# A change to a kernel

A Trainium2 kernel in Tile for eight cores. Each change is traced through the code before it is run; then its result is given, and at the end why.

## The inputs

From the reference program:

~~~python
D_MODEL = 1024
BATCH = 1
SEQ = 512
DEPTH = 1
N_HEADS = 8
HEAD_DIM = 64
ATTN_WIDTH = N_HEADS * HEAD_DIM
MOBA_BLOCK = 256
MOBA_TOPK = 3
Q_CHUNK = 128
SSM_GROUP = 16
SSM_GROUPS = 32
SSM_WIDTH = SSM_GROUP * SSM_GROUPS
SSM_STATE = 64
DT_MIN = 1e-3
DT_MAX = 1e-1
D_FF = 2816
EPS = 1e-6
IN_WIDTH = 3 * ATTN_WIDTH + SSM_WIDTH + 2 * D_MODEL
SPLIT_POINTS = (ATTN_WIDTH, 2 * ATTN_WIDTH, 3 * ATTN_WIDTH, 3 * ATTN_WIDTH + SSM_WIDTH,
                3 * ATTN_WIDTH + SSM_WIDTH + D_MODEL)
kernel_name = "hybrid_moba_s5_macaron"
_drawn_inputs = setup_float32
def setup_float32(seed: int = 0) -> dict:
    key = jax.random.key(0)
    ks = jax.random.split(key, 32)
    L = DEPTH
    f32 = jnp.float32
    def w(k, shape, fan_in):
        return jax.random.normal(k, shape, f32) * fan_in ** -0.5
    def gain(k, shape):
        return 1.0 + 0.02 * jax.random.normal(k, shape, f32)
    n = jnp.arange(SSM_STATE, dtype=f32)
    lam_re = -0.5 + 0.01 * jax.random.normal(ks[10], (L, SSM_GROUPS, SSM_STATE), f32)
    lam_im = math.pi * n + 0.01 * jax.random.normal(ks[11], (L, SSM_GROUPS, SSM_STATE), f32)
    log_dt = jax.random.uniform(ks[12], (L, SSM_GROUPS), f32, math.log(DT_MIN), math.log(DT_MAX))
    return {
        "x": jax.random.normal(ks[0], (BATCH, SEQ, D_MODEL), f32),
        "ffn1_norm": gain(ks[1], (L, D_MODEL)),
        "ffn1_w_gate": w(ks[2], (L, D_MODEL, D_FF), D_MODEL),
        "ffn1_w_up": w(ks[3], (L, D_MODEL, D_FF), D_MODEL),
        "ffn1_w_down": w(ks[4], (L, D_FF, D_MODEL), D_FF),
        "mix_norm": gain(ks[5], (L, D_MODEL)),
        "w_in": w(ks[6], (L, D_MODEL, IN_WIDTH), D_MODEL),
        "w_attn_up": w(ks[7], (L, ATTN_WIDTH, D_MODEL), ATTN_WIDTH),
        "ssm_lambda_re": lam_re,
        "ssm_lambda_im": lam_im,
        "ssm_log_dt": log_dt,
        "ssm_b_re": w(ks[13], (L, SSM_GROUPS, SSM_STATE, SSM_GROUP), 2 * SSM_GROUP),
        "ssm_b_im": w(ks[14], (L, SSM_GROUPS, SSM_STATE, SSM_GROUP), 2 * SSM_GROUP),
        "ssm_c_re": w(ks[15], (L, SSM_GROUPS, SSM_GROUP, SSM_STATE), 2 * SSM_STATE),
        "ssm_c_im": w(ks[16], (L, SSM_GROUPS, SSM_GROUP, SSM_STATE), 2 * SSM_STATE),
        "ssm_d": jax.random.normal(ks[17], (L, SSM_WIDTH), f32),
        "w_ssm_glu": w(ks[18], (L, SSM_WIDTH, 2 * D_MODEL), SSM_WIDTH),
        "w_out": w(ks[19], (L, D_MODEL, D_MODEL), D_MODEL),
        "ffn2_norm": gain(ks[20], (L, D_MODEL)),
        "ffn2_w_gate": w(ks[21], (L, D_MODEL, D_FF), D_MODEL),
        "ffn2_w_up": w(ks[22], (L, D_MODEL, D_FF), D_MODEL),
        "ffn2_w_down": w(ks[23], (L, D_FF, D_MODEL), D_FF),
        "final_norm": gain(ks[24], (D_MODEL,)),
    }
def setup_float32(seed=0):
    import zlib
    import numpy as np
    out = dict(_drawn_inputs(seed))
    spreads = {}
    factors = {'ffn1_norm': 6.06,
     'mix_norm': 8.0,
     'ssm_lambda_re': 64.0,
     'ssm_lambda_im': 42.76,
     'ssm_log_dt': 44.16,
     'ssm_b_re': 61.216,
     'ssm_b_im': 62.296,
     'ssm_c_re': 60.176,
     'ssm_c_im': 61.352,
     'ffn2_norm': 7.618,
     'final_norm': 8.142}
    for name, (base, spread) in spreads.items():
        noise = np.random.default_rng([zlib.crc32(name.encode()), seed]).standard_normal(out[name].shape)
        drawn = base * np.exp(spread * noise) if base else spread * noise
        out[name] = __import__('jax').numpy.asarray(drawn.astype(out[name].dtype))
    for name, factor in factors.items():
        out[name] = (out[name] * factor).astype(out[name].dtype)
    return out
def setup_inputs():
    return {k: jnp.asarray(v).astype(jnp.bfloat16) for k, v in setup_float32(0).items()}
~~~

## The kernel

This version passes the check below. Parts that the changes do not touch are left out, as marked.

~~~python
import math
import numpy as np
import ml_dtypes
import concourse.bass as bass
from concourse import mybir
from concourse.libnrt import CoreAddress, get_dma_mask_from_physical, logical_to_physical_core_id
ACT = mybir.ActivationFunctionType
ALU = mybir.AluOpType
AX = mybir.AxisListType
BF = mybir.dt.bfloat16
F32 = mybir.dt.float32
FH = mybir.dt.float16
XS = 1.0 / 16.0
AS = 1.0 / 32.0
GROUPS = [list(range(8))]
ALL8 = ("core_a", "core_b", "hbm")
EPS = 1e-6
FT = (128, 128, 96)
FO = (0, 128, 256)
PB = (0, 1, 6, 7)
def input_shard_spec():
    return {
# ... lines 23 to 37 left out
def kernel(tc, ins, outs):
    nc = tc.nc
    out = outs[0]
    pid = nc.sync.partition_id()
    ident_np = np.eye(128, dtype=np.float32)
    mask_np = np.where(np.arange(128)[None, :] <= np.arange(128)[:, None], 0.0, -1e30)
# ... lines 44 to 53 left out
    for h in range(8):
# ... lines 55 to 57 left out
        kb[h, 2:] = 1.0
    kb_d = nc.inline_tensor(kb.astype(np.float16), name="kb_tab")
    with tc.tile_pool(name="wp", bufs=1) as wp, tc.tile_pool(name="sp", bufs=1) as sp, tc.tile_pool(
        name="wk", bufs=2
    ) as wk, tc.tile_pool(name="ps", bufs=1, space=bass.MemoryType.PSUM) as pp, tc.manual_schedule(
        engines={mybir.EngineType.PE, mybir.EngineType.DVE, mybir.EngineType.Activation, mybir.EngineType.SP}
    ):
        turn = [0, 0]
        def bank(n, shape, dtype=F32):
            return pp.tile(shape, dtype, name=f"bk{n}", tag=f"bk{n}")
        def psum(shape, dtype=F32):
            turn[0] += 1
            return bank((turn[0] - 1) % 6, shape, dtype)
        def psum2(shape, dtype=F32):
            turn[1] += 1
            return bank(6 + (turn[1] - 1) % 2, shape, dtype)
        I32 = mybir.dt.int32
        def rsqrt(o, v, shape, name):
            b = wk.tile(shape, I32, name=name + "b")
            yield nc.vector.tensor_scalar(b[:], v.bitcast(I32), 1, None, op0=ALU.logical_shift_right)
            yield nc.vector.tensor_scalar(o.bitcast(I32), b[:], -1.0, 1597463007.0, op0=ALU.mult, op1=ALU.add)
            a = wk.tile(shape, F32, name=name + "a")
            for _ in range(2):
                yield nc.vector.tensor_tensor(a[:], o, o, op=ALU.mult)
                yield nc.vector.scalar_tensor_tensor(a[:], a[:], -0.5, v, op0=ALU.mult, op1=ALU.mult)
                yield nc.vector.scalar_tensor_tensor(o, a[:], 1.5, o, op0=ALU.add, op1=ALU.mult)
        def interleave(*chains):
            live = [iter(c) for c in chains]
            while live:
                for c in list(live):
                    if next(c, live) is live:
                        live.remove(c)
        gn1_row = sp.tile([8, 128], BF, name="gn1_row")
        nc.scalar.dma_start(out=gn1_row[:], in_=ins["ffn1_norm"][0, :].rearrange("(k p) -> k p", p=128))
        zero = sp.tile([128, 512], BF, name="zero")
        nc.vector.memset(zero[:], 0.0)
        def keep_clock(n, ps_):
            for _ in range(n):
                nc.tensor.matmul(ps_[:], zero[:, 0:128], zero[:], start=True, stop=True)
        psz = psum([128, 512])
        keep_clock(5, psz)
        ident_t = sp.tile([128, 128], BF, name="ident_t")
# ... lines 100 to 105 left out
        xr = sp.tile([128, 4, 1024], BF, name="xr", tag="t0")
        wg1 = wp.tile([128, 8, 352], BF, name="wg1", tag="wgt")
        wu1 = wp.tile([128, 8, 352], BF, name="wu1", tag="wut")
        g1v = ins["ffn1_w_gate"][0].rearrange("(k p) f -> p k f", p=128)
        u1v = ins["ffn1_w_up"][0].rearrange("(k p) f -> p k f", p=128)
        for q in range(4):
            nc.sync.dma_start(
                out=xr[:, :, q * 256:(q + 1) * 256],
                in_=ins["x"][0, :, q * 256:(q + 1) * 256].rearrange("(t p) d -> p t d", p=128),
            )
            nc.sync.dma_start(out=wg1[:, 2 * q:2 * q + 2, :], in_=g1v[:, 2 * q:2 * q + 2, :])
            nc.sync.dma_start(out=wu1[:, 2 * q:2 * q + 2, :], in_=u1v[:, 2 * q:2 * q + 2, :])
        cf = sp.tile([128, 329], F32, name="cf")
        nc.sync.dma_start(out=cf[:], in_=cf_d[:, :])
        cbf = sp.tile([128, 384], BF, name="cbf")
        nc.sync.dma_start(out=cbf[:], in_=cbf_d[:, :])
        xo = sp.tile([64, 1024], BF, name="xo")
        nc.sync.dma_start(out=xo[:], in_=ins["x"][0, bass.ds(pid * 64, 64), :])
        wd1 = wp.tile([128, 3, 1024], BF, name="wd1")
        nc.sync.dma_start(out=wd1[:, 0:2, :], in_=ins["ffn1_w_down"][0, 0:256, :].rearrange("(k p) d -> p k d", p=128))
        nc.sync.dma_start(out=wd1[0:96, 2, :], in_=ins["ffn1_w_down"][0, 256:352, :])
        lam = sp.tile([128, 2, 3], BF, name="lam")
        ldv = ins["ssm_log_dt"][0].rearrange("(a b) -> b a", b=2)
# ... lines 129 to 138 left out
        gn_row = sp.tile([16, 128], BF, name="gn_row")
        for i, n in enumerate(("mix_norm", "ffn2_norm")):
            nc.sync.dma_start(out=gn_row[i * 8:(i + 1) * 8, :], in_=ins[n][0, :].rearrange("(k p) -> k p", p=128))
        warm = sp.tile([1, 8], F32, name="warm")
        nc.vector.memset(warm[:], 0.0)
        def act_table(func):
            nc.scalar.activation(out=warm[:], in_=warm[:], func=func)
        act_table(ACT.Exp)
        bld = sp.tile([128, 2, 2, 16], BF, name="bld")
        for i, n in enumerate(("ssm_b_re", "ssm_b_im")):
            nc.gpsimd.dma_start(out=bld[:, i, :, :], in_=ins[n][0].rearrange("(a b) p h -> (b p) a h", b=2))
        cld = sp.tile([32, 2, 128], BF, name="cld")
# ... lines 151 to 156 left out
        dld = sp.tile([128, 4], BF, name="dld")
# ... lines 158 to 160 left out
        wi = wp.tile([128, 8, 512], BF, name="wi")
        wiv = ins["w_in"][0].rearrange("(k p) f -> p k f", p=128)
        for i in range(4):
            nc.sync.dma_start(out=wi[:, :, i * 64:(i + 1) * 64], in_=wiv[:, :, bass.ds(pid * 64 + i * 512, 64)])
        for i in range(2):
            nc.sync.dma_start(
                out=wi[:, :, 256 + i * 128:384 + i * 128], in_=wiv[:, :, bass.ds(pid * 128 + 2048 + i * 1024, 128)]
            )
        qa = sp.tile([66, 512], FH, name="qa")
        ka = sp.tile([66, 512], FH, name="ka")
        nc.sync.dma_start(out=ka[64:66, :], in_=kb_d[bass.ds(pid, 1), 0:2, :].rearrange("o r s -> (o r) s"))
        nc.sync.dma_start(out=qa[64:66, :], in_=kb_d[0, 2:4, :])
        wau = wp.tile([128, 4, 1024], BF, name="wau")
        wgl = wp.tile([128, 4, 2048], BF, name="wgl")
        v4 = ins["w_attn_up"][0].rearrange("(r b p) f -> r b p f", b=4, p=16)
        for b in range(4):
            nc.sync.dma_start(out=wau[:, b, :], in_=v4[:, b])
        g4 = ins["w_ssm_glu"][0].rearrange("(r b p) f -> r b p f", b=4, p=16)
        for b in range(2):
            nc.sync.dma_start(out=wgl[:, b, :], in_=g4[:, b])
        wo = wp.tile([128, 8, 1024], BF, name="wo")
        wg2 = wp.tile([128, 8, 352], BF, name="wg2", tag="wgt")
        wu2 = wp.tile([128, 8, 352], BF, name="wu2", tag="wut")
        wd2 = wp.tile([128, 3, 1024], BF, name="wd2")
        identh = sp.tile([128, 128], FH, name="identh")
        nc.vector.tensor_copy(identh[:], ident)
        idxs = sp.tile([128, 128], BF, name="idxs")
        nc.vector.tensor_scalar(idxs[:], ident, XS, None, op0=ALU.mult)
        onesm = sp.tile([128, 128], BF, name="onesm")
        nc.vector.memset(onesm[:], 1.0 / 1024.0)
        selb = sp.tile([128, 4, 240], FH, name="selb")
# ... lines 192 to 196 left out
        sel2 = sp.tile([128, 8, 112], FH, name="sel2")
# ... lines 198 to 202 left out
        pb = sp.tile([128, 2, 2, 240], FH, name="pb")
        nc.gpsimd.memset(pb[:], 0.0)
        gn = sp.tile([128, 24], F32, name="gn")
        g1x = sp.tile([128, 8], F32, name="g1x")
        ssx = sp.tile([128, 16], F32, name="ssx")
        rsx = sp.tile([128, 4], F32, name="rsx")
        hT = sp.tile([128, 8, 512], FH, name="hT", tag="t2")
        psgu = [psum([128, 512]) for _ in range(4)]
        pst = {}
        def xtrans(k):
            pst[k] = psum2([128, 512], BF)
            for t in range(4):
                nc.tensor.transpose(pst[k][:, t * 128:(t + 1) * 128], xr[:, t, k * 128:(k + 1) * 128], ident)
        def xsquares(q):
            for t in range(4):
                junk = wk.tile([128, 256], BF, name="junk")
                xv = xr[:, t, q * 256:(q + 1) * 256]
                acc = ssx[:, 4 * t + q:4 * t + q + 1]
                if t == 0 or (t == 1 and q < 3):
                    nc.scalar.activation(out=junk[:], in_=xv, func=ACT.Square, accum_out=acc)
                else:
                    nc.vector.scalar_tensor_tensor(junk[:], xv, 1.0, xv, op0=ALU.mult, op1=ALU.mult, accum_out=acc)
        def xquarter(q):
            for k in (2 * q, 2 * q + 1):
                xtrans(k)
            if q == 0:
                psg = psum([128, 8], BF)
                nc.tensor.transpose(psg[:], gn1_row[:], ident[0:8, 0:8])
                nc.vector.tensor_scalar(g1x[:], psg[:], XS, None, op0=ALU.mult)
# ... lines 232 to 236 left out
            else:
                nc.scalar.activation(out=hT[:, k, :], in_=pst[k][:], func=ACT.Copy, scale=g1x[:, k:k + 1])
            k += 1
            nc.scalar.activation(out=hT[:, k, :], in_=pst[k][:], func=ACT.Copy, scale=g1x[:, k:k + 1])
            if q == 0:
                xsquares(q)
        def gu1(q, fs):
            for f in fs:
                for k in (2 * q, 2 * q + 1):
                    for i, w in enumerate((wg1, wu1)):
                        nc.tensor.matmul(
                            psgu[2 * f + i][0:FT[f], :], w[:, k, FO[f]:FO[f] + FT[f]], hT[:, k, :],
                            start=(k == 0), stop=(k == 7),
                        )
        lamf = sp.tile([128, 2, 3], F32, name="lamf")
        lr = lamf[:, :, 0]
        li = lamf[:, :, 1]
        dt = sp.tile([128, 2], F32, name="dt")
# ... lines 255 to 264 left out
        msx = sp.tile([128, 4], F32, name="msx")
        def rms0():
            yield nc.vector.tensor_reduce(
                out=msx[:], in_=ssx[:].rearrange("p (t h) -> p t h", h=4), axis=AX.X, op=ALU.add
            )
            yield nc.vector.tensor_scalar(
                msx[:], msx[:], XS * XS / 1024.0, EPS * XS * XS, op0=ALU.mult, op1=ALU.add
            )
            yield from rsqrt(rsx[:], msx[:], [128, 4], "rx")
        lrdt = sp.tile([128, 2], F32, name="lrdt")
        th = sp.tile([128, 2], F32, name="th")
        MAGIC = 12582912.0
        C1 = 6.28125
        C2 = 2 * math.pi - C1
        PI = 3.1415925
        def reduce_angle(ang, shape, name):
            n = wk.tile(shape, F32, name=name + "n")
            yield nc.vector.tensor_scalar(n[:], ang, 1.0 / (2 * math.pi), MAGIC, op0=ALU.mult, op1=ALU.add)
            yield nc.vector.tensor_scalar(n[:], n[:], -MAGIC, None, op0=ALU.add)
            yield nc.vector.scalar_tensor_tensor(ang, n[:], -C1, ang, op0=ALU.mult, op1=ALU.add)
            yield nc.vector.scalar_tensor_tensor(ang, n[:], -C2, ang, op0=ALU.mult, op1=ALU.add)
        sines = []
        def sincos(ang, shape, sin_out, cos_out, name):
            m = wk.tile(shape, F32, name=name + "m")
            m2 = wk.tile(shape, F32, name=name + "m2")
            yield nc.vector.tensor_scalar(m[:], ang, math.pi / 2, -2 * math.pi, op0=ALU.is_gt, op1=ALU.mult)
            yield nc.vector.tensor_scalar(m2[:], ang, PI, -PI, op0=ALU.min, op1=ALU.max)
            yield nc.vector.scalar_tensor_tensor(m[:], ang, math.pi / 2, m[:], op0=ALU.add, op1=ALU.add)
            yield nc.vector.tensor_scalar(m[:], m[:], PI, -PI, op0=ALU.min, op1=ALU.max)
            sines.append((sin_out, m2))
            sines.append((cos_out, m))
        def emit_sines():
            while sines:
                o, m = sines.pop(0)
                nc.scalar.activation(out=o, in_=m[:], func=ACT.Sin)
        sh9 = [128, 2, 9]
        mg = sp.tile(sh9, F32, name="mg")
        ph = sp.tile(sh9, F32, name="ph")
        den = sp.tile([128, 2], F32, name="den")
        tq = sp.tile([128, 2], F32, name="tq")
        ar = sp.tile(sh9, F32, name="ar")
        ai = sp.tile(sh9, F32, name="ai")
        rs0 = sp.tile([128, 512], F32, name="rs0")
        sh64 = [128, 2, 64]
        an64 = sp.tile(sh64, F32, name="an64")
        cosT = sp.tile(sh64, F32, name="cosT")
        sinT = sp.tile(sh64, F32, name="sinT")
        jb = jramp.unsqueeze(1).to_broadcast(sh9)
        def poles():
# ... lines 314 to 321 left out
            act_table(ACT.Silu)
            yield nc.vector.reciprocal(den[:], den[:])
            yield from reduce_angle(ph[:], sh9, "r9")
            yield from sincos(ph[:], sh9, ai[:], ar[:], "s9")
        def phases():
            yield nc.vector.tensor_tensor(
                an64[:], ph[:, :, 8:9].to_broadcast(sh64), cramp.unsqueeze(1).to_broadcast(sh64), op=ALU.mult
            )
            yield from reduce_angle(an64[:], sh64, "r64")
            yield from sincos(an64[:], sh64, sinT[:], cosT[:], "s64")
        interleave(rms0(), poles())
        emit_sines()
        psrb = psum([128, 512])
        for t in range(4):
            nc.tensor.matmul(
# ... lines 337 to 343 left out
        act1 = sp.tile([128, 3, 512], FH, name="act1")
        def glu(n, pg, pu, rs, o):
            tg = wk.tile([128, 512], F32, name="tg")
            nc.vector.tensor_tensor(tg[0:n, :], pg[0:n, :], rs[0:n, :], op=ALU.mult)
            sg = wk.tile([128, 512], FH, name="sg")
            nc.scalar.activation(out=sg[0:n, :], in_=tg[0:n, :], func=ACT.Silu)
            tu = wk.tile([128, 512], FH, name="tu", tag="tu")
            nc.vector.scalar_tensor_tensor(tu[0:n, :], pu[0:n, :], AS, rs[0:n, :], op0=ALU.mult, op1=ALU.mult)
            return lambda: nc.vector.tensor_tensor(o(0), o(sg), o(tu), op=ALU.mult)
        nc.gpsimd.tensor_tensor(ar[:], ar[:], mg[:], op=ALU.mult)
        nc.gpsimd.tensor_tensor(ai[:], ai[:], mg[:], op=ALU.mult)
        nr = sp.tile([128, 2], F32, name="nr")
        t3 = sp.tile([128, 2], F32, name="t3")
        fr = sp.tile([128, 2], F32, name="fr")
        fi = sp.tile([128, 2], F32, name="fi")
# ... lines 359 to 367 left out
        def run(chain):
            interleave(chain)
        def cmul(V, o_r, o_i, xr_, xi_, yr_, yi_, shape, name, neg=None):
            a1 = sp.tile(shape, F32, name="cm1" + name, tag="cm1" + name)
            a2 = sp.tile(shape, F32, name="cm2" + name, tag="cm2" + name)
            yield V.tensor_tensor(a1[:], xr_, yr_, op=ALU.mult)
            yield V.tensor_tensor(a2[:], xi_, yi_, op=ALU.mult)
            yield V.tensor_tensor(o_r, a1[:], a2[:], op=ALU.subtract)
            a3 = sp.tile(shape, F32, name="cm3" + name, tag="cm3" + name)
            a4 = sp.tile(shape, F32, name="cm4" + name, tag="cm4" + name)
            yr_, yi_ = neg or (yr_, yi_)
            yield V.tensor_tensor(a3[:], xr_, yi_, op=ALU.mult)
            yield V.tensor_tensor(a4[:], xi_, yr_, op=ALU.mult)
            yield V.tensor_tensor(o_i, a3[:], a4[:], op=ALU.add)
        bb = sp.tile([128, 2, 2, 16], F32, name="bb")
# ... lines 383 to 390 left out
        for f in range(2):
            fin_.append(glu(128, psgu[2 * f], psgu[2 * f + 1], rs0, lambda v, f=f: act1[:, f, :] if v == 0 else v[:]))
        for q in fin_:
            q()
        glu(96, psgu[4], psgu[5], rs0, lambda v: act1[0:96, 2, :] if v == 0 else v[0:96, :])()
        psg2 = psum([128, 16], BF)
        nc.tensor.transpose(psg2[:], gn_row[:], ident[0:16, 0:16])
        nc.scalar.copy(out=gn[:, 8:24], in_=psg2[:])
        psc = psum([128, 2, 32], BF)
        for i in range(2):
            nc.tensor.transpose(psc[:, i, :], cld[:, i, :], ident[0:32, 0:32])
        cc_ = sp.tile([128, 2, 2, 16], F32, name="cc_")
        nc.scalar.copy(out=cc_[:].rearrange("p i a h -> p (i a h)"), in_=psc[:].rearrange("p i x -> p (i x)"))
        ccn = sp.tile([128, 2, 2, 16], F32, name="ccn")
        nc.scalar.mul(ccn[:], cc_[:], -1.0)
        pso = psum([128, 8, 64], BF)
        for k in range(8):
            nc.tensor.transpose(pso[:, k, :], xo[:, k * 128:(k + 1) * 128], ident[0:64, 0:64])
        xoT = sp.tile([128, 8, 64], BF, name="xoT")
        nc.scalar.copy(out=xoT[:], in_=pso[:])
        dec = sp.tile([128, 2, 2, 64], F32, name="dec")
# ... lines 412 to 414 left out
        ab = [sp.tile([128, 2, 8, 16], FH, name=f"ab{a}") for a in range(2)]
        ca = [sp.tile([128, 2, 9, 16], FH, name=f"ca{a}") for a in range(2)]
        s8 = [128, 8, 16]
        s9 = [128, 9, 16]
        def ab_chain(V, a):
            return cmul(
                V, ab[a][:, 0], ab[a][:, 1],
                ar[:, a, 0:8].unsqueeze(2).to_broadcast(s8), ai[:, a, 0:8].unsqueeze(2).to_broadcast(s8),
                bb[:, 0, a].unsqueeze(1).to_broadcast(s8), bb[:, 1, a].unsqueeze(1).to_broadcast(s8), s8, "ab",
            )
        def ca_chain(a):
            return cmul(
                nc.vector, ca[a][:, 0], ca[a][:, 1],
                ar[:, a, :].unsqueeze(2).to_broadcast(s9), ai[:, a, :].unsqueeze(2).to_broadcast(s9),
                cc_[:, 0, a].unsqueeze(1).to_broadcast(s9), cc_[:, 1, a].unsqueeze(1).to_broadcast(s9), s9, f"ca{a}",
                neg=(ccn[:, 0, a].unsqueeze(1).to_broadcast(s9), ccn[:, 1, a].unsqueeze(1).to_broadcast(s9)),
            )
        for a in range(2):
            run(ab_chain(nc.gpsimd, a))
        interleave(ca_chain(0), phases())
        interleave(ca_chain(1))
        ys1 = [sp.tile([128, 8, 128], FH, name=f"ys1_{i}", tag=f"ys{i}") for i in range(4)]
        yr1 = [sp.tile([128, 8, 128], FH, name=f"yr1_{i}", tag=f"yr{i}") for i in range(4)]
        x1s = sp.tile([128, 8, 64], FH, name="x1s")
        x1g = [sp.tile([128, 128], FH, name=f"x1g_{i}") for i in range(4)]
        x1T = sp.tile([128, 4, 8, 128], FH, name="x1T", tag="t1")
        rs1 = sp.tile([128, 64], F32, name="rs1")
        rsa = sp.tile([128, 8, 64], F32, name="rsa")
        for hf in range(2):
            psd = [(psum2 if hf == 1 and dl < 2 else psum)([128, 512]) for dl in range(4)]
            for fs in (((0, 1), (2,)), ((0, 1, 2),))[hf]:
                for dl in range(4):
                    d0 = (hf * 4 + dl) * 128
                    for f in fs:
                        nc.tensor.matmul(
                            psd[dl][:], wd1[0:FT[f], f, d0:d0 + 128], act1[0:FT[f], f, :], start=(f == 0), stop=(f == 2)
                        )
            for dl in range(4):
                o = ys1[hf * 2 + dl // 2][:, :, (dl % 2) * 64:(dl % 2 + 1) * 64]
                i_ = psd[dl][:].rearrange("p (s r) -> p s r", s=8)
                if hf == 1 and dl == 2:
                    nc.vector.tensor_copy(o, i_)
# ... lines 457 to 461 left out
        dcol = sp.tile([128, 4], F32, name="dcol")
        jdh = sp.tile([128, 128], FH, name="jdh")
        diagd = sp.tile([128, 4, 128], FH, name="diagd")
        nc.vector.tensor_copy(dcol[:], dld[:])
        nc.vector.tensor_copy(jdh[:], jd)
        def make_diagd(a):
            for g in (2 * a, 2 * a + 1):
                nc.vector.tensor_scalar(diagd[:, g, :], ident, dcol[:, g:g + 1], None, op0=ALU.mult)
        make_diagd(0)
        with tc.collective(replica_groups=GROUPS, shared_outs=[y[:] for y in yr1] + [x1T[:], rsa[:]], sems=9) as cc:
            for pc in range(4):
                inc = cc.remote_dma_broadcast_einops(
                    yr1[pc][:], ys1[pc][:], remote_sem=cc.sems[pc], rearrange="R p S f -> S p R f"
                )
                cc.wait_inc(cc.sems[pc], inc, acquire=[yr1[pc][:]])
            win = sp.tile([128, 2, 2, 128], FH, name="win")
            tsb = sp.tile([128, 4, 128], FH, name="tsb")
            def win_mats():
                psw = bank(7, [128, 4, 128], FH)
                for a in range(2):
                    for i in range(2):
                        nc.tensor.transpose(psw[:, a * 2 + i, :], ab[a][:, i].rearrange("p j h -> p (j h)"), identh[:])
                return lambda: nc.scalar.copy(
                    out=win[:].rearrange("p a i x -> p (a i x)"), in_=psw[:].rearrange("p y x -> p (y x)")
                )
            def t_mats(a, alloc):
                pstt = [alloc([128, 128]) for _ in range(2)]
                n = 0
                for l in range(8):
                    w0 = 112 - 16 * (7 - l)
                    for i in range(2):
                        for b in range(2):
                            if n == 0:
                                nc.tensor.matmul(pstt[b][:], diagd[:, 2 * a + b, :], jdh[:], start=True, stop=False)
                            nc.tensor.matmul(
                                pstt[b][:, l * 16:128], pb[b * 64:(b + 1) * 64, a, i, w0:w0 + 128],
                                ca[a][b * 64:(b + 1) * 64, i, 0:8 - l, :].rearrange("p j h -> p (j h)"),
                                start=False, stop=(n == 15),
                            )
                        n += 1
                def evac():
                    for b in range(2):
                        nc.scalar.copy(out=tsb[:, 2 * a + b, :], in_=pstt[b][:])
                return evac
            pss = bank(6, [128, 64])
            sqs = []
            def sqmm(ps_, pc):
                for dl in range(2):
                    nc.tensor.matmul(
                        ps_[:], onesm[:], sqs[pc][:, dl * 64:(dl + 1) * 64], start=(pc == 0 and dl == 0), stop=(pc == 3 and dl == 1)
                    )
            x1v = {}
            def x1sum(pc):
                psx = psum([128, 128])
                nc.tensor.matmul(
                    psx[:], idxs[:], xoT[:, pc * 2:pc * 2 + 2, :].rearrange("p k r -> p (k r)"), start=True, stop=False
                )
                for r in range(8):
                    nc.tensor.matmul(psx[:], identh[:], yr1[pc][:, r, :], start=False, stop=(r == 7))
                p3 = psx[:].rearrange("p (k r) -> p k r", k=2)
                nc.vector.tensor_tensor(
                    x1g[pc][:].rearrange("p (k r) -> p k r", k=2), p3,
                    gn[:, 8 + pc * 2:10 + pc * 2].unsqueeze(2).to_broadcast([128, 2, 64]), op=ALU.mult,
                )
                sq = sp.tile([128, 128], BF, name=f"sq{pc}")
                nc.scalar.activation(out=sq[:], in_=psx[:], func=ACT.Square)
                sqs.append(sq)
                nc.vector.tensor_copy(x1s[:, pc * 2:pc * 2 + 2, :], p3)
            x1sum(0)
            x1sum(1)
            make_diagd(1)
            x1sum(2)
            win_evac = win_mats()
            t_evac = t_mats(0, psum)
            x1sum(3)
            win_evac()
            for pc in range(4):
                inc = cc.remote_dma_broadcast_einops(
                    x1T[:, pc], x1g[pc][:], remote_sem=cc.sems[4 + pc], repeat="R p f -> S p R f"
                )
                cc.wait_inc(cc.sems[4 + pc], inc, acquire=[x1T[:, pc]])
            psp = {}
            def proj(pc, qs):
                for q in qs:
                    c = (1, 0, 2, 3)[q]
                    if pc == 0:
                        psp[q] = bank(PB[q], [128, 512])
                    for dl in range(2):
                        k = pc * 2 + dl
                        nc.tensor.matmul(
                            psp[q][:], wi[:, k, c * 128:(c + 1) * 128], x1T[:, pc, :, dl * 64:(dl + 1) * 64],
                            start=(k == 0), stop=(k == 7),
                        )
            proj(0, (0,))
            for pc in range(4):
                sqmm(pss, pc)
            epst = sp.tile([128, 1], F32, name="epst")
            nc.gpsimd.memset(epst[:], EPS * XS * XS)
            ss1 = sp.tile([128, 64], F32, name="ss1")
            nc.scalar.activation(out=ss1[:], in_=pss[:], func=ACT.Sqrt, bias=epst[:])
            nc.vector.reciprocal(rs1[:], ss1[:])
            t_evac()
            act_table(ACT.Gelu_apprx_tanh)
            inc = cc.remote_dma_broadcast_einops(rsa[:], rs1[:], remote_sem=cc.sems[8], repeat="R p f -> S p R f")
            cc.wait_inc(cc.sems[8], inc, acquire=[rsa[:]])
            proj(0, (1,))
            proj(1, (0, 1))
            for q in range(2):
                for pc in range(2, 4):
                    proj(pc, (q,))
        gate = sp.tile([1, 160], F32, name="gate")
        nc.sync.dma_start(out=gate[0:1, 0:64], in_=rsa[0:1, 7, :])
        for b in range(2, 4):
            nc.sync.dma_start(out=wgl[:, b, :], in_=g4[:, b])
        wov = ins["w_out"][0].rearrange("(k p) f -> p k f", p=128)
        for h in range(4):
            nc.sync.dma_start(out=wo[:, h * 2:h * 2 + 2, :], in_=wov[:, h * 2:h * 2 + 2, :])
        rsaf = rsa[:].rearrange("p s r -> p (s r)")
        vu = sp.tile([128, 512], FH, name="vu")
        nc.vector.tensor_tensor(vu[:], psp[0][:], rsaf, op=ALU.mult)
        nc.vector.tensor_tensor(ka[0:64, :], psp[1][64:128, :], rsaf[64:128, :], op=ALU.mult)
        nc.vector.scalar_tensor_tensor(qa[0:64, :], psp[1][0:64, :], 0.125, rsaf[0:64, :], op0=ALU.mult, op1=ALU.mult)
        gts = [sp.tile([128, 512], FH, name=f"gts{i}") for i in range(2)]
        gtm = [wk.tile([128, 512], FH, name="tu", tag="tu") for _ in range(2)]
        psV = [bank(2 + i, [128, 2, 64]) for i in range(2)]
        for b in range(2):
            for l in range(8):
                for a in range(2):
                    w0 = 112 - 16 * (7 - l)
                    r = slice(64 + 32 * a, 96 + 32 * a)
                    nc.tensor.matmul(
                        psV[a][:, b, :], selb[r, 2 * a + b, w0:w0 + 128], vu[r, l:512:8], start=(l == 0), stop=(l == 7)
                    )
        vsb = sp.tile([128, 4, 64], FH, name="vsb")
        for a in range(2):
            nc.scalar.copy(out=vsb[:, 2 * a:2 * a + 2, :], in_=psV[a][:])
        cats = sp.tile([128, 512], FH, name="cats")
        cata = sp.tile([64, 512], FH, name="cata")
# ... lines 600 to 605 left out
        SB = ((1, 0), (1, 128), (0, 0), (5, 0))
        def scores(t):
            kk = (t + 1) * 128
            if t == 0:
                bk = sb
            else:
                bk = bank(SB[t][0], [128, 512])
            psS[t] = bk[:, SB[t][1]:SB[t][1] + kk]
            nc.tensor.matmul(psS[t], qa[:, t * 128:(t + 1) * 128], ka[:, 0:kk], start=True, stop=False)
            nc.tensor.matmul(psS[t][:, kk - 128:kk], ident, mask, start=False, stop=True)
            return bk
        def rowmax(t, eng=nc.vector):
            kk = (t + 1) * 128
            nm[t] = sp.tile([128, 1], F32, name=f"nm{t}")
            nc.vector.tensor_reduce(out=nm[t][:], in_=psS[t], axis=AX.X, op=ALU.max, negate=True)
        def expo(t):
            kk = (t + 1) * 128
            pt[t] = sp.tile([128, 512], FH, name=f"pt{t}")
            rsum[t] = sp.tile([128, 1], F32, name=f"rsum{t}")
            nc.scalar.activation(out=pt[t][:, 0:kk], in_=psS[t], func=ACT.Exp, bias=nm[t][:], accum_out=rsum[t][:])
        def diag(t, eng=nc.vector):
            dg[t] = sp.tile([128, 128], FH, name=f"dg{t}")
            nc.vector.reciprocal(rsum[t][:], rsum[t][:])
            eng.tensor_scalar(dg[t][:], ident, rsum[t][:], None, op0=ALU.mult)
        ptt = {}
        def ptrans(t, bk, c0=0):
            ptt[t] = bk[:, c0:c0 + (t + 1) * 128]
            for j in range(t + 1):
                nc.tensor.matmul(
                    ptt[t][:, j * 128:(j + 1) * 128], pt[t][:, j * 128:(j + 1) * 128], dg[t][:], start=True, stop=True
                )
        def pevac(t, copy):
            pts[t] = sp.tile([128, 512], FH, name=f"pts{t}")
            copy(out=pts[t][:, 0:(t + 1) * 128], in_=ptt[t])
        def pv(t):
            for j in range(t + 1):
                nc.tensor.matmul(
                    pso2[:, t * 128:(t + 1) * 128], vs[:, j, :], pts[t][:, j * 128:(j + 1) * 128], start=(j == 0), stop=(j == t)
                )
        sh4 = [128, 2, 2, 64]
        z1 = sp.tile(sh4, FH, name="z1")
        z2 = sp.tile(sh4, FH, name="z2")
        zz = sp.tile(sh4, FH, name="zz")
        gg = sp.tile(sh4, FH, name="gg")
        st = sp.tile(sh4, FH, name="st")
        fl = "p a i c -> p (a i c)"
        cosb = cosT[:].unsqueeze(2).to_broadcast(sh4)
        sinb = sinT[:].unsqueeze(2).to_broadcast(sh4)
        proj(0, (3,))
        psX = bank(4, [128, 2, 2, 64])
        for g in range(4):
            a, b = g // 2, g % 2
            for i in range(2):
                nc.tensor.matmul(
                    psX[b * 64:(b + 1) * 64, a, i, :], win[:, a, i, b * 64:(b + 1) * 64], vsb[:, g, :], start=True, stop=True
                )
        nc.vector.tensor_tensor(z1[:], psX[:], cosb, op=ALU.mult)
        nc.vector.tensor_tensor(z2[:], psX[:], sinb, op=ALU.mult)
        nc.vector.tensor_tensor(zz[:, :, 0], z1[:, :, 0], z2[:, :, 1], op=ALU.add)
        nc.vector.tensor_tensor(zz[:, :, 1], z1[:, :, 1], z2[:, :, 0], op=ALU.subtract)
        nc.vector.tensor_tensor_scan(
            gg[:].rearrange(fl), dec[:].rearrange(fl), zz[:].rearrange(fl), 0.0, op0=ALU.mult, op1=ALU.add
        )
        nc.vector.tensor_tensor(z1[:], gg[:], cosb, op=ALU.mult)
        nc.vector.tensor_tensor(z2[:], gg[:], sinb, op=ALU.mult)
        nc.vector.tensor_tensor(st[:, :, 0], z1[:, :, 0], z2[:, :, 1], op=ALU.subtract)
        nc.vector.tensor_tensor(st[:, :, 1], z1[:, :, 1], z2[:, :, 0], op=ALU.add)
        turn[0] = 2
        t_evac = t_mats(1, psum)
        scores(3)
        scores(2)
        sb = scores(1)
        scores(0)
        t_evac()
        psY = [bank((4, 6)[i], [128, 2, 64]) for i in range(2)]
        for g in range(4):
            nc.tensor.matmul(
                psY[g % 2][:, g // 2, :], tsb[:, g, :], vsb[:, g, :], start=(g < 2), stop=False, skip_group_check=True
            )
        psv = bank(2, [128, 4, 64], FH)
        for j in range(4):
            nc.tensor.transpose(psv[:, j, :], vu[0:64, j * 128:(j + 1) * 128], identh[0:64, 0:64])
        vs = sp.tile([128, 4, 64], FH, name="vs")
        nc.scalar.copy(out=vs[:], in_=psv[:])
        proj(1, (3,))
        for a in range(2):
            for i in range(2):
# ... lines 693 to 699 left out
        yg = sp.tile([128, 4, 64], FH, name="yg")
        for b in range(2):
            nc.scalar.activation(out=yg[:, b:4:2, :], in_=psY[b][:], func=ACT.Gelu_apprx_tanh)
        act_table(ACT.Exp)
        proj(2, (3,))
        psU = [bank((3, 4)[i], [128, 4, 64]) for i in range(2)]
        for l in range(4):
            for g in range(4):
                for h in range(2):
                    w0 = 48 - 16 * g
                    r = slice(h * 64, h * 64 + 64)
                    nc.tensor.matmul(
                        psU[h][64:128, l, :], sel2[r, h * 4 + l, w0:w0 + 64], yg[r, g, :], start=(g == 0), stop=(g == 3)
                    )
        proj(3, (3,))
        catv = cats[64:128, :].rearrange("p (c l) -> p l c", l=8)
        for h in range(2):
            nc.vector.tensor_copy(catv[:, h * 4:h * 4 + 4], psU[h][64:128])
        for t in (3, 2, 1, 0):
            expo(t)
        proj(0, (2,))
        diag(3)
        nc.vector.tensor_tensor(gtm[1][:], psp[3][:], rsaf, op=ALU.mult)
        proj(1, (2,))
        ptrans(3, bank(3, [128, 512]))
        diag(2)
        pevac(3, nc.vector.tensor_copy)
        ptrans(2, bank(4, [128, 512]))
        pt01 = bank(2, [128, 512])
        diag(1)
        ptrans(1, pt01)
        diag(0)
        ptrans(0, pt01, 256)
        pevac(2, nc.scalar.copy)
        pevac(1, nc.vector.tensor_copy)
        pevac(0, nc.vector.tensor_copy)
        nc.scalar.activation(out=gts[1][:], in_=gtm[1][:], func=ACT.Tanh, scale=0.5)
        proj(2, (2,))
        pso2 = bank(5, [64, 512])
        for t in (3, 2, 1, 0):
            pv(t)
        nc.scalar.copy(out=cata[:], in_=pso2[:])
        proj(3, (2,))
        nc.vector.tensor_tensor(gtm[0][:], psp[2][:], rsaf, op=ALU.mult)
        nc.scalar.activation(out=gts[0][:], in_=gtm[0][:], func=ACT.Tanh, scale=0.5)
        nc.sync.dma_start(out=gate[0:1, 64:96], in_=cata[0:1, 448:512].bitcast(F32))
        g2v = ins["ffn2_w_gate"][0].rearrange("(k p) f -> p k f", p=128)
        u2v = ins["ffn2_w_up"][0].rearrange("(k p) f -> p k f", p=128)
        for h in range(4):
            nc.sync.dma_start(out=wg2[:, h * 2:h * 2 + 2, :], in_=g2v[:, h * 2:h * 2 + 2, :])
            nc.sync.dma_start(out=wu2[:, h * 2:h * 2 + 2, :], in_=u2v[:, h * 2:h * 2 + 2, :])
        gto = sp.tile([128, 2, 8, 64], FH, name="gto")
        cato = sp.tile([128, 2, 4, 64], FH, name="cato")
        with tc.collective(replica_groups=GROUPS, shared_outs=[gto[:], cato[:]], sems=4) as cc:
            def gate_out(i):
                inc = cc.remote_dma_broadcast_einops(
                    gto[:, i], gts[i][:], remote_sem=cc.sems[i], rearrange="R p (S f) -> S p R f", sizes={"S": 8}
                )
                cc.wait_inc(cc.sems[i], inc, acquire=[gto[:, i]])
            def cat_out(i):
                inc = cc.remote_dma_broadcast_einops(
                    cato[:, i], cats[64:128, :] if i else cata[:], remote_sem=cc.sems[2 + i],
                    rearrange="R (b p) (S f) -> S (R p) b f", sizes={"S": 8, "b": 4},
                )
                cc.wait_inc(cc.sems[2 + i], inc, acquire=[cato[:, i]])
# ... lines 765 to 767 left out
            gate_out(0)
        psG = [bank(i, [128, 4, 64]) for i in (0, 1)]
        psVv = [bank(i, [128, 4, 64]) for i in (3, 4)]
        psA = [bank(i, [128, 4, 64]) for i in (2, 7)]
        def up(ps_, w_, off, i, ms):
            for m in ms:
                for b in range(4):
                    nc.tensor.matmul(
                        ps_[:, m - ms[0], :], w_[:, b, off + m * 128:off + (m + 1) * 128], cato[:, i, b, :],
                        start=(b == 0), stop=(b == 3),
                    )
        tG = sp.tile([128, 8, 64], FH, name="tG")
        m1 = sp.tile([128, 8, 64], FH, name="m1")
        m2 = sp.tile([128, 8, 64], FH, name="m2")
        mg2 = sp.tile([128, 8, 64], FH, name="mg2")
        psW = [bank(i, [128, 2, 64]) for i in (5, 0, 1, 6)]
        def wout(pc, ks):
            for k in ks:
                for m in range(2):
                    nc.tensor.matmul(
                        psW[pc][:, m, :], wo[:, k, (pc * 2 + m) * 128:(pc * 2 + m + 1) * 128], mg2[:, k, :],
                        start=(k == 0 and m == 0), stop=(k == 7), skip_group_check=True,
                    )
        for h in range(2):
            hs = slice(h * 4, h * 4 + 4)
            up(psG[h], wgl, 1024, 1, range(h * 4, h * 4 + 4))
            nc.scalar.activation(out=tG[:, hs], in_=psG[h][:], func=ACT.Tanh, scale=0.5)
        nc.vector.tensor_scalar(m2[:], gto[:, 1], 0.5, 0.5, op0=ALU.mult, op1=ALU.add)
        nc.vector.scalar_tensor_tensor(tG[:], tG[:], 1.0, m2[:], op0=ALU.add, op1=ALU.mult)
# ... lines 797 to 804 left out
        for h in range(2):
            hs = slice(h * 4, h * 4 + 4)
            nc.vector.tensor_tensor(mg2[:, hs], m1[:, hs], tG[:, hs], op=ALU.add)
        keep_clock(2, bank(3, [128, 512]))
        act_table(ACT.Sqrt)
        for pc in range(4):
            wout(pc, range(4))
        x2s = sp.tile([128, 8, 64], FH, name="x2s")
        x2g = [sp.tile([128, 128], FH, name=f"x2g_{i}") for i in range(4)]
        x2T = sp.tile([128, 4, 8, 128], FH, name="x2T", tag="t2")
        rs2 = sp.tile([128, 64], F32, name="rs2")
        rsb = sp.tile([128, 8, 64], F32, name="rsb")
        pss2 = psum2([128, 64])
        sqs = []
        for pc in range(4):
            wout(pc, range(4, 8))
            x2p = x2s[:, pc * 2:pc * 2 + 2, :]
            nc.vector.scalar_tensor_tensor(x2p, psW[pc][:], XS * 0.5, x1s[:, pc * 2:pc * 2 + 2, :], op0=ALU.mult, op1=ALU.add)
            nc.vector.tensor_tensor(
                x2g[pc][:].rearrange("p (k r) -> p k r", k=2), x2p,
                gn[:, 16 + pc * 2:18 + pc * 2].unsqueeze(2).to_broadcast([128, 2, 64]), op=ALU.mult,
            )
            sq = sp.tile([128, 128], BF, name=f"sqb{pc}")
            nc.scalar.activation(out=sq[:].rearrange("p (k r) -> p k r", k=2), in_=x2p, func=ACT.Square)
            sqs.append(sq)
        psR = psum([64, 8, 128], FH)
        rrow = sp.tile([64, 1024], FH, name="rrow")
        resid = sp.tile([128, 2, 256], FH, name="resid")
        for pc in range(4):
# ... lines 834 to 836 left out
        ss2 = sp.tile([128, 64], F32, name="ss2")
        nc.scalar.activation(out=ss2[:], in_=pss2[:], func=ACT.Sqrt, bias=epst[:])
        nc.vector.reciprocal(rs2[:], ss2[:])
        act_table(ACT.Silu)
        with tc.collective(replica_groups=GROUPS, shared_outs=[x2T[:], rsb[:]], sems=5) as cc:
            for pc in range(4):
                inc = cc.remote_dma_broadcast_einops(
# ... lines 844 to 847 left out
            cc.wait_inc(cc.sems[4], inc, acquire=[rsb[:]])
        nc.sync.dma_start(out=gate[0:1, 96:160], in_=x2T[0:1, 1, 7, :].bitcast(F32))
        nc.sync.dma_start(out=wd2[:, 0:2, :], in_=ins["ffn2_w_down"][0, 0:256, :].rearrange("(k p) d -> p k d", p=128))
        nc.sync.dma_start(out=wd2[0:96, 2, :], in_=ins["ffn2_w_down"][0, 256:352, :])
        rsbf = rsb[:].rearrange("p s r -> p (s r)")
        nc.vector.tensor_copy(rrow[:], psR[:].rearrange("p k x -> p (k x)"))
        for t in range(4):
            nc.sync.dma_start(
                out=resid[(t % 2) * 64:(t % 2) * 64 + 64, t // 2, :],
                in_=rrow[t * 16:(t + 1) * 16, :].rearrange("i (j c) -> i j c", j=4),
            )
        act2 = sp.tile([128, 3, 512], FH, name="act2")
        psgu = [(psum if i < 4 else psum2)([128, 512]) for i in range(6)]
        def gu2(f, ks):
            for k in ks:
                for i, w in enumerate((wg2, wu2)):
                    nc.tensor.matmul(
                        psgu[2 * f + i][0:FT[f], :], w[:, k, FO[f]:FO[f] + FT[f]],
                        x2T[:, k // 2, :, (k % 2) * 64:(k % 2 + 1) * 64], start=(k == 0), stop=(k == 7),
                    )
        fina = sp.tile([128, 2, 8, 256], BF, name="fina", tag="t1")
        nc.vector.memset(fina[:], 0.0)
        for pc in range(2):
# ... lines 871 to 875 left out
        for f in range(3):
            n = FT[f]
            glu(n, psgu[2 * f], psgu[2 * f + 1], rsbf, lambda v: (
                act2[0:n, f, :].rearrange("p (t s i) -> p s t i", t=4, s=8) if v == 0
                else v[0:n, :].rearrange("p (s t i) -> p s t i", s=8, t=4)
            ))()
        gfin = sp.tile([128, 256], BF, name="gfin")
        for j in range(4):
            nc.sync.dma_start(out=gfin[j::4, :], in_=ins["final_norm"][j * 256:(j + 1) * 256].partition_broadcast(32))
        ys2 = [sp.tile([128, 1024], FH, name=f"ys2_{i}", tag=f"ys{i}") for i in range(4)]
        yr2 = sp.tile([128, 2, 8, 256], FH, name="yr2", tag="t0")
        fin = sp.tile([128, 2, 256], BF, name="fin")
        def half(tile, t):
            return tile[(t % 2) * 64:(t % 2) * 64 + 64, t // 2]
        def down(t, fs, psd):
            for f in fs:
                for dh in range(2):
                    nc.tensor.matmul(
                        psd[dh][:], act2[0:FT[f], f, t * 128:(t + 1) * 128], wd2[0:FT[f], f, dh * 512:(dh + 1) * 512],
                        start=(f == 0), stop=(f == 2),
                    )
        def evac(t, psd):
            nc.vector.tensor_copy(ys2[t][:, 0:512], psd[0][:])
            nc.scalar.copy(out=ys2[t][:, 512:1024], in_=psd[1][:])
        pid_all = nc.partition_id()
        act_table(ACT.Sqrt)
        psd = {t: [psum([128, 512]) for _ in range(2)] for t in range(2)}
        for t in range(2):
            down(t, (0, 1), psd[t])
# ... lines 905 to 907 left out
        for t in range(2, 4):
            psd[t] = [psum([128, 512]) for _ in range(2)]
            down(t, (0, 1, 2), psd[t])
            evac(t, psd[t])
        with tc.collective(replica_groups=GROUPS, shared_outs=[yr2[:]], sems=4) as cc:
            for t in range(4):
                inc = cc.remote_dma_broadcast_einops(
# ... lines 915 to 918 left out
        ssf = sp.tile([128, 4], F32, name="ssf")
        msf = sp.tile([128, 4], F32, name="msf")
        rsf = sp.tile([128, 4], F32, name="rsf")
        pieces = ((slice(0, 128), 0), (slice(0, 64), 1), (slice(64, 128), 1))
        psf = [psum2([128, 256]), psum2([128, 256]), psum([128, 256])]
        def fin_add(n, rs):
            bs, c = pieces[n]
            for r in rs:
                nc.tensor.matmul(
                    psf[n][bs, :], identh[bs, bs], yr2[bs, c, r, :] if r < 8 else resid[bs, c, :],
                    start=(r == 8), stop=(r == 7),
                )
        def fin_square(n):
            bs, c = pieces[n]
            sqf = wk.tile([128, 256], BF, name="sqf")
            nc.scalar.activation(out=sqf[bs, :], in_=psf[n][bs, :], func=ACT.Square, accum_out=ssf[bs, n:n + 1])
        def fin_norm(n):
            bs, c = pieces[n]
            psn = psum([128, 1])
            nc.tensor.matmul(psn[bs, :], pairm[bs, bs], ssf[bs, n:n + 1], start=True, stop=True)
            nc.scalar.activation(out=msf[bs, n:n + 1], in_=psn[bs, :], func=ACT.Sqrt, bias=epst[bs, :])
            nc.vector.reciprocal(rsf[bs, n:n + 1], msf[bs, n:n + 1])
            nc.vector.scalar_tensor_tensor(
                fin[bs, c, :], psf[n][bs, :], rsf[bs, n:n + 1], gfin[bs, :], op0=ALU.mult, op1=ALU.mult
            )
# ... lines 944 to 953 left out
        fin_norm(2)
        with tc.collective(replica_groups=GROUPS, shared_outs=[fina[:]], sems=3) as cc:
            for arm in tc.SwitchCoreId([mybir.EngineType.Pool]):
                rank = arm.logical % 8
# ... lines 958 to 967 left out
        ov = out[0].rearrange("(r t i) (j c) -> t (i j) r c", r=8, t=4, j=4)
        with tc.If(pid_all == 0):
            for t in range(4):
                nc.sync.dma_start(out=ov[t], in_=half(fina, t))
~~~

## The check

Each version is built for the chip and then run in the instruction-level simulator with its race detector on. The run must end, and the outputs must be finite and agree with the reference within bounds. A version can fail by a data race, a semaphore race, a deadlock, NaN or inf, wrong values, a read of memory that it has not written, or a refusal by the build. The simulator fills memory that was never written with NaN and refuses most reads of bytes that still belong to an earlier tile. Tile gives a tile its slot at its first write; tiles of one tag take their slots in the order in which the code first writes them, while other ready work may be reordered; a deadlock over slots is found when the kernel is built. The race detector takes semaphore waits and drains, with what follows from them, as order. Queue order serves between TensorE's matmuls and transposes, except in the row-tile case below; on another engine it does not order a compute instruction's write after an earlier compute instruction's read, whatever the distance. It also counts as data races, when nothing orders them, two engines on one PSUM bank and 32-partition quadrant, reads included; two matmuls from different row tiles of one tiling mode into one bank and quadrant; and two Pool instructions in which different Q7 cores both read or both write the same 16 partitions, the cores being counted from each operand's start partition. A wait on an engine's compute instruction covers its earlier compute instructions. Most reads of SBUF or PSUM bytes last written under another tensor's name are refused, padding included.

## Change 1, to the kernel above

~~~diff
--- before.py
+++ after.py
@@ -438,8 +438,8 @@
         x1s = sp.tile([128, 8, 64], FH, name="x1s")
         x1g = [sp.tile([128, 128], FH, name=f"x1g_{i}") for i in range(4)]
         x1T = sp.tile([128, 4, 8, 128], FH, name="x1T", tag="t1")
-        rs1 = sp.tile([128, 64], F32, name="rs1")
-        rsa = sp.tile([128, 8, 64], F32, name="rsa")
+        rs1 = sp.tile([128, 64], FH, name="rs1")
+        rsa = sp.tile([128, 8, 64], FH, name="rsa")
         for hf in range(2):
             psd = [(psum2 if hf == 1 and dl < 2 else psum)([128, 512]) for dl in range(4)]
             for fs in (((0, 1), (2,)), ((0, 1, 2),))[hf]:
@@ -484,8 +484,8 @@
                 return lambda: nc.scalar.copy(
                     out=win[:].rearrange("p a i x -> p (a i x)"), in_=psw[:].rearrange("p y x -> p (y x)")
                 )
-            def t_mats(a, alloc):
-                pstt = [alloc([128, 128]) for _ in range(2)]
+            def t_mats(a, banks):
+                pstt = [bank(n, [128, 128]) for n in banks]
                 n = 0
                 for l in range(8):
                     w0 = 112 - 16 * (7 - l)
@@ -512,7 +512,7 @@
                     )
             x1v = {}
             def x1sum(pc):
-                psx = psum([128, 128])
+                psx = bank(2 + pc, [128, 128])
                 nc.tensor.matmul(
                     psx[:], idxs[:], xoT[:, pc * 2:pc * 2 + 2, :].rearrange("p k r -> p (k r)"), start=True, stop=False
                 )
@@ -526,15 +526,15 @@
                 sq = sp.tile([128, 128], BF, name=f"sq{pc}")
                 nc.scalar.activation(out=sq[:], in_=psx[:], func=ACT.Square)
                 sqs.append(sq)
-                nc.vector.tensor_copy(x1s[:, pc * 2:pc * 2 + 2, :], p3)
-            x1sum(0)
-            x1sum(1)
+                return lambda: nc.vector.tensor_copy(x1s[:, pc * 2:pc * 2 + 2, :], p3)
+            keeps = [x1sum(0), x1sum(1)]
             make_diagd(1)
-            x1sum(2)
+            keeps.append(x1sum(2))
             win_evac = win_mats()
-            t_evac = t_mats(0, psum)
-            x1sum(3)
+            t_evac = t_mats(0, (1, 6))
             win_evac()
+            t_evac()
+            keeps.append(x1sum(3))
             for pc in range(4):
                 inc = cc.remote_dma_broadcast_einops(
                     x1T[:, pc], x1g[pc][:], remote_sem=cc.sems[4 + pc], repeat="R p f -> S p R f"
@@ -560,8 +560,9 @@
             ss1 = sp.tile([128, 64], F32, name="ss1")
             nc.scalar.activation(out=ss1[:], in_=pss[:], func=ACT.Sqrt, bias=epst[:])
             nc.vector.reciprocal(rs1[:], ss1[:])
-            t_evac()
             act_table(ACT.Gelu_apprx_tanh)
+            for q in keeps:
+                q()
             inc = cc.remote_dma_broadcast_einops(rsa[:], rs1[:], remote_sem=cc.sems[8], repeat="R p f -> S p R f")
             cc.wait_inc(cc.sems[8], inc, acquire=[rsa[:]])
             proj(0, (1,))
@@ -570,12 +571,12 @@
                 for pc in range(2, 4):
                     proj(pc, (q,))
         gate = sp.tile([1, 160], F32, name="gate")
-        nc.sync.dma_start(out=gate[0:1, 0:64], in_=rsa[0:1, 7, :])
+        nc.sync.dma_start(out=gate[0:1, 0:64], in_=rsa[0:1, 0:2, :].rearrange("p s r -> p (s r)").bitcast(F32))
         for b in range(2, 4):
             nc.sync.dma_start(out=wgl[:, b, :], in_=g4[:, b])
         wov = ins["w_out"][0].rearrange("(k p) f -> p k f", p=128)
-        for h in range(4):
-            nc.sync.dma_start(out=wo[:, h * 2:h * 2 + 2, :], in_=wov[:, h * 2:h * 2 + 2, :])
+        for h in range(8):
+            nc.sync.dma_start(out=wo[:, h, :], in_=wov[:, h, :])
         rsaf = rsa[:].rearrange("p s r -> p (s r)")
         vu = sp.tile([128, 512], FH, name="vu")
         nc.vector.tensor_tensor(vu[:], psp[0][:], rsaf, op=ALU.mult)
@@ -670,8 +671,7 @@
         nc.vector.tensor_tensor(z2[:], gg[:], sinb, op=ALU.mult)
         nc.vector.tensor_tensor(st[:, :, 0], z1[:, :, 0], z2[:, :, 1], op=ALU.subtract)
         nc.vector.tensor_tensor(st[:, :, 1], z1[:, :, 1], z2[:, :, 0], op=ALU.add)
-        turn[0] = 2
-        t_evac = t_mats(1, psum)
+        t_evac = t_mats(1, (2, 3))
         scores(3)
         scores(2)
         sb = scores(1)
@@ -717,30 +717,29 @@
             nc.vector.tensor_copy(catv[:, h * 4:h * 4 + 4], psU[h][64:128])
         for t in (3, 2, 1, 0):
             expo(t)
-        proj(0, (2,))
+        nc.vector.tensor_tensor(gtm[1][:], psp[3][:], rsaf, op=ALU.mult)
+        for pc in range(3):
+            proj(pc, (2,))
+        pt01 = bank(2, [128, 512])
         diag(3)
-        nc.vector.tensor_tensor(gtm[1][:], psp[3][:], rsaf, op=ALU.mult)
-        proj(1, (2,))
+        diag(2)
         ptrans(3, bank(3, [128, 512]))
-        diag(2)
         pevac(3, nc.vector.tensor_copy)
         ptrans(2, bank(4, [128, 512]))
-        pt01 = bank(2, [128, 512])
+        proj(3, (2,))
         diag(1)
+        diag(0)
         ptrans(1, pt01)
-        diag(0)
         ptrans(0, pt01, 256)
         pevac(2, nc.scalar.copy)
         pevac(1, nc.vector.tensor_copy)
         pevac(0, nc.vector.tensor_copy)
         nc.scalar.activation(out=gts[1][:], in_=gtm[1][:], func=ACT.Tanh, scale=0.5)
-        proj(2, (2,))
+        nc.vector.tensor_tensor(gtm[0][:], psp[2][:], rsaf, op=ALU.mult)
         pso2 = bank(5, [64, 512])
         for t in (3, 2, 1, 0):
             pv(t)
         nc.scalar.copy(out=cata[:], in_=pso2[:])
-        proj(3, (2,))
-        nc.vector.tensor_tensor(gtm[0][:], psp[2][:], rsaf, op=ALU.mult)
         nc.scalar.activation(out=gts[0][:], in_=gtm[0][:], func=ACT.Tanh, scale=0.5)
         nc.sync.dma_start(out=gate[0:1, 64:96], in_=cata[0:1, 448:512].bitcast(F32))
         g2v = ins["ffn2_w_gate"][0].rearrange("(k p) f -> p k f", p=128)
~~~

### Trace

1. The hunks, in order:
   - `rs1` and `rsa` go from F32 to FH.
   - `t_mats` takes bank numbers instead of an allocator.
   - `x1sum` uses `bank(2 + pc)` and returns the `x1s` copy as a closure.
   - `t_mats(0, (1, 6))`; `t_evac()` moves before `x1sum(3)`, and its later call goes.
   - `keeps` run after `act_table(ACT.Gelu_apprx_tanh)`.
   - The first `gate` DMA reads `rsa[0:1, 0:2, :]` bitcast to F32; `wo` is loaded in eight DMAs.
   - `turn[0] = 2` goes; `t_mats(1, (2, 3))`.
   - The attention tail moves `proj(.., (2,))`, `gtm[1]`, `gtm[0]`, `diag(2)`, `diag(0)` and the `pt01` call.

2. Dtype of `rs1`/`rsa`. `nc.vector.reciprocal(rs1[:], ss1[:])` reads F32 SBUF and writes FH SBUF; VectorE computes in fp32, so only the result is rounded, by about 2^-11 relative. Can it leave fp16 range? `ss1` is the root mean square of x1 scaled by 1/16, plus an epsilon. With x near unit scale and an FFN term of moderate size, the reciprocal lies around 1 to 16, far from 65504 and from subnormals. Readers are `vu`, `ka`, `qa` and both `gtm`, elementwise products whose outputs are already FH. Each has one PSUM input and one SBUF input, which is legal. The added error is no larger than the output rounding.

3. The broadcast of `rs1`: source [128,64] FH, destination [128,8,64] FH, so both sides carry 128-byte runs. The same run length occurs in `gts` to `gto` (64 FH). `inc` is returned by the call and passed to `cc.wait_inc(cc.sems[8], inc, acquire=[rsa[:]])`, so no semaphore constant goes stale. `sems=9` still covers 0 to 8.

4. `gate`: `rsa[0:1, 0:2, :]` is 2*64 = 128 FH = 256 bytes, contiguous in the partition; bitcast gives 64 F32, matching `gate[0:1, 0:64]`. The acquire names all of `rsa`, so rows 0 and 1 are as safe as row 7 was. The later `gate` writes use columns 64:96 and 96:160, disjoint.

5. `wo`: `h` = 0..7 writes `wo[:, h, :]` from `wov[:, h, :]`, shape [128,1024] each; all eight slices are covered once. `wout` reads `wo[:, k, ...]` for k = 0..7. No gap.

6. Bank 6 in the first collective. `pss = bank(6, [128, 64])` is called after the `t_mats` definition and before `t_mats(0, (1, 6))`. Does the earlier call block the later tile? A slot is given at first write. The first write of `pstt[1]` is in `t_mats`; `pss` is first written by `sqmm(pss, pc)`, after `proj(0, (0,))`. `t_evac()` reads both `pstt` tiles before that. Bank 6 therefore goes down-projection tile, `pstt[1]`, `pss`; each tile's last read precedes the next first write in the code. Had `t_evac` stayed in its old place, after `pss` was written and read, bank 6 would have cycled; the moved line closes this.

7. Bank 1: `pstt[0]` is evacuated by the same `t_evac()`. `psp[1]` is written at `proj(0, (1,))`, after `keeps`. Closed.

8. Banks 2 to 5: `x1sum(0)`..`x1sum(3)` hold 2, 3, 4, 5 until `for q in keeps: q()`. What first writes fall in between? `win_mats` uses 7, `t_mats` 1 and 6, `proj(0, (0,))` bank 0, `sqmm` bank 6. None is in 2..5. The next ones are `psV` on 2 and 3, `psX` on 4 and `scores(3)` on 5, all after the collective. The `psd` tiles formerly in these banks are evacuated in the `hf` loop. Each closure binds its own call's `pc` and `p3`, so all eight `x1s` columns are written: 0:2, 2:4, 4:6, 6:8. `x1s` is next read in the x2 stage, far later.

9. Can engines wait in a circle here? PE: x1sum 0, 1, 2, win, t_mats, x1sum 3. ACT: Square 0, 1, 2, win copy, two `tsb` copies, Square 3. DVE: the `x1g` products with `make_diagd(1)`, then the reciprocal, then the keeps. Every wait points backwards. The DVE product and ACT Square of one `psx` share a bank; Tile serialises same-bank pairs of engines. `t_mats(0)` needs `diagd[:, 0:2]`, from `make_diagd(0)`. Closed.

10. Different row tiles in `t_mats`: b = 0 and b = 1 use partitions 0:64 and 64:128 as rows, but write `pstt[0]` and `pstt[1]`, distinct banks (1/6, then 2/3). No shared bank.

11. `t_mats(1, (2, 3))`: the old `turn[0] = 2` also gave banks 2 and 3. `psV` there is read into `vsb` earlier, and `psv` takes bank 2 after `t_evac()`.

12. The turn phase afterwards. Without the reset, `psR` may land on some bank b in 0..5; some earlier lines are left out, so b is not computed. Does b matter? At `psR`'s first write all `psW`, `psG`, `psVv`, `psA` tiles have their reads already in the code. Then `psgu` takes b+1..b+4 (mod 6) plus two `psum2`; after them the `psd` pairs take b+5, b | b+1, b+2 | b+3, b+4 | b+5, b. The printed explicit-bank calls all lie before `psR`, so the pattern is only rotated and reuse distances are unchanged. Harmless.

13. The attention tail. `psp[3]` on bank 7 is complete after `proj(3, (3,))`; `gtm[1]` may read it. `psp[2]` on bank 6 follows `psY[1]`, whose Gelu read is earlier. Its four `proj` parts run pc = 0, 1, 2 then 3, with start at k=0 and stop at k=7; `gtm[0]` is traced after the last. Does PE's `proj(3, (2,))` between `ptrans` calls hurt? It accumulates in bank 6, while `ptrans` writes 3, 4 and 2.

14. `diag(t)` needs `rsum[t]` from `expo(t)`, all issued earlier on ACT. DVE: gtm1, diag3, diag2, pevac3, diag1, diag0, pevac1, pevac0, gtm0. PE's `ptrans(3)` needs diag3 and `ptrans(1)` diag1; no backward need. `pt01` is called earlier, but bank 2's previous tile `psv` is read into `vs` before. Banks 3 and 4 held `psU`, read into `cats`. `gtm[1]` is still first written before `gtm[0]`, in two `tu` slots, both read by Tanh before the later `glu`.

15. Weighing: no fault was found. The riskiest new access is `pstt[1]` on bank 6 ahead of `pss`, closed by `t_evac()` before `sqmm`; next are the held `psx` banks, closed by the keeps running before `psV`. A small doubt remains over fp16 rounding against an unseen bound. The forecast is a pass.

Verdict before the run: it passes the check (chance of passing: 88 in 100).

### Result

The version was refused by the build.

~~~text
ValueError: Not accumulating in float32! This might be a precision bug. Fix or silence `with nc.allow_low_precision(reason=...):`
~~~

## Trying a fix

The message refuses an instruction whose result is narrower than float32 where the builder asks for float32; it prints no line. Change 1 narrows only `rs1` and `rsa`. The sole arithmetic instruction that writes either is `nc.vector.reciprocal(rs1[:], ss1[:])`, whose output went from F32 to FH. The readers of `rsaf` already wrote FH outputs and built before. The other printed reciprocals write F32 tiles: `den`, `rsum[t]`, `rs2`, `rsf`. The line that set it off is therefore `rs1 = sp.tile([128, 64], FH, name="rs1")`. A repair can take the reciprocal in F32 and round it afterwards. `ss1` is F32 and has no other reader, so it can hold the reciprocal in place, and a `tensor_copy` can fill `rs1`. Making `rs1` F32 again would mismatch the FH broadcast destination `rsa`.

~~~diff
--- before.py
+++ after.py
@@ -560,5 +560,6 @@
             ss1 = sp.tile([128, 64], F32, name="ss1")
             nc.scalar.activation(out=ss1[:], in_=pss[:], func=ACT.Sqrt, bias=epst[:])
-            nc.vector.reciprocal(rs1[:], ss1[:])
+            nc.vector.reciprocal(ss1[:], ss1[:])
+            nc.vector.tensor_copy(rs1[:], ss1[:])
             act_table(ACT.Gelu_apprx_tanh)
             for q in keeps:
~~~

The reciprocal now has an F32 output, and the cast is a plain copy such as the kernel already uses, so the refusal should go. No tile or SBUF space is added; Tile orders the copy after the in-place reciprocal and the broadcast after the copy. The remaining risk is a fault that the early refusal hid: the held `psx` banks, the bank 6 hand-over, the shifted `psum` turn over left-out lines, or fp16 rounding. The trace argues against each, so a pass is likely. Chance of passing: 87 in 100.

The patched version passed the check.

The run confirms that an F32 reciprocal followed by a copy into FH `rs1` builds and passes; the patched version was not run on a chip. The patch satisfies the build's rule and keeps the other edits of change 1. It gives up only the direct write, adding one VectorE copy. VectorE computes in fp32, so `rs1` should hold the same rounded values. The patch therefore quiets the build's precision guard rather than adding precision: the broadcast still carries float16 values. The printed lines show no other place to mend.

## Why change 1 failed

The message names no instruction, but together with the patched run it gives the rule that decides the case: the builder refuses a float16 output of `reciprocal` unless low precision is explicitly allowed. It is not a ban on every float16 VectorE result: `vu`, an FH tile, is written by a plain `tensor_tensor` multiply in the passing kernel, and the patched version fills `rs1` by a copy. Before the change, `rs1` being F32 protected the line. The refusal comes while building, before any program exists.

On a chip. The build refuses this version, so no program exists and nothing reaches a chip.

The trace in hindsight. Step 2 went wrong. It quoted the very call and noted that it "reads F32 SBUF and writes FH SBUF", then asked only about range, rounding and later readers. It assumed that the builder takes a float16 output of `reciprocal` as it takes one of a multiply. The check's "a refusal by the build" and the F32 output of every other printed `reciprocal` together called for that question.

Step 15 carried the gap on: its remaining doubt was "fp16 rounding against an unseen bound", a matter of values and not of the build, and its forecast of a pass was false. Step 2's range of 1 to 16 was an estimate, not computed from the inputs; the patched version's pass bears out only that fp16 is accurate enough there.

The bank counts of steps 6 to 8 and 11, the 256 bytes of step 4 and the orders of steps 9, 13 and 14 hold. The patched version keeps those edits and passes as a whole.

To carry over. When a change narrows a tile from F32 to float16, list every instruction that writes it and check each against the builder's low-precision rule as well as against range; a `reciprocal` needs an F32 output, which a separate copy can round, or an explicit `nc.allow_low_precision`, although a plain multiply into float16 builds as it stands.
